# A change to a kernel

A Trainium2 kernel in Tile. Each change is traced through the code before it is run; then its result is given, and at the end why.

## The inputs

From the reference program:

~~~python
D_MODEL = 1024
BATCH = 1
SEQ = 1024
DEPTH = 1
DEC_BATCH = 1
DEC_SEQ = 1024
PAST_LEN = 128
D_ATTN = D_MODEL // 2
ATTN_HEAD_DIM = 64
ATTN_HEADS = D_ATTN // ATTN_HEAD_DIM
DILATED_BRANCHES = ((128, 1), (512, 4), (2048, 16))
REL_BUCKETS = 32
REL_MAX_DIST = 1024
D_SSD = D_MODEL - D_ATTN
SSD_HEAD_DIM = 64
SSD_HEADS = D_SSD // SSD_HEAD_DIM
SSD_GROUPS = 2
SSD_STATE = 128
SSD_CONV = 5
SSD_CHUNK = 128
D_FF = -(-8 * D_MODEL // (3 * 256)) * 256
D_IN_PROJ = 3 * D_ATTN + 2 * D_SSD + 2 * SSD_GROUPS * SSD_STATE + 2 * SSD_HEADS
DEEPNORM_ALPHA = (2 * DEPTH) ** 0.25
DEEPNORM_BETA = (8 * DEPTH) ** -0.25
NORM_EPS = 1e-5
kernel_name = 'hymba_ssd_dilated_encoder'
_first_inputs = setup_inputs
_narrow_inputs = setup_inputs
~~~

The reference program's inputs, by name, type and shape:

~~~text
x_prompt: float32 [1, 1024, 1024]
x_sample: float32 [1, 1024, 1024]
rel_bias: float32 [32, 8]
w_in: float32 [1, 1024, 3088]
conv_w: float32 [1, 5, 1024]
conv_b: float32 [1, 1024]
dt_bias_fwd: float32 [1, 8]
dt_bias_bwd: float32 [1, 8]
a_log_fwd: float32 [1, 8]
a_log_bwd: float32 [1, 8]
d_skip: float32 [1, 8]
attn_norm_g: float32 [1, 512]
ssd_norm_g: float32 [1, 512]
w_out: float32 [1, 1024, 1024]
ln1_g: float32 [1, 1024]
ln1_b: float32 [1, 1024]
w_gate: float32 [1, 1024, 2816]
w_up: float32 [1, 1024, 2816]
w_down: float32 [1, 2816, 1024]
ln2_g: float32 [1, 1024]
ln2_b: float32 [1, 1024]
~~~

## The kernel

This version passes the check below.

~~~python
import math
from contextlib import ExitStack, contextmanager
import numpy as np
import concourse.bass as bass
import concourse.tile as tile
from concourse import mybir
F32 = mybir.dt.float32
F32R = mybir.dt.float32r
I32 = mybir.dt.int32
AF = mybir.ActivationFunctionType
ALU = mybir.AluOpType
PSUM = bass.MemoryType.PSUM
DRAM = bass.MemoryType.DRAM
P = 128
S = 1024
D = 1024
H = 8
NT = S // P
NF = 2816 // P
ALPHA = 2 ** 0.25
EPS = 1e-5
BIG = 1e30
WT = 1088
def _bucket(rel):
    half, max_exact = 16, 8
    ret = (rel > 0).astype(np.int32) * half
    n = np.abs(rel)
    large = max_exact + (np.log(np.maximum(n, 1) / max_exact)
                         / math.log(1024 / max_exact) * (half - max_exact)).astype(np.int32)
    large = np.minimum(large, half - 1)
    return ret + np.where(n < max_exact, n, large)
def _constants():
    rel1 = np.arange(384) - 127 - 64
    d = np.arange(128) - 63
    rel2 = np.concatenate([4 * d + dl for dl in range(-3, 4)])
    rels = np.concatenate([rel1, 4 * rel2, 16 * d])
    onehot = (np.arange(32)[:, None] == _bucket(rels)[None, :]).astype(np.float32)
    out = np.concatenate([np.abs(rel1) > 64, np.abs(rel2) > 64])
    mask = np.broadcast_to(np.where(out, np.float32(BIG), np.float32(0)), (8, out.size)).copy()
    i = np.arange(P)
    sq = np.concatenate([i[:, None] == i[None, :], i[:, None] <= i[None, :],
                         i[:, None] >= i[None, :], np.ones((P, P), bool)], axis=1).astype(np.float32)
    return onehot, mask, sq
def _feature_chunks(w):
    k, n = w.shape
    return np.ascontiguousarray(w.reshape(k // P, P, n // P, P).transpose(2, 1, 0, 3))
def _column_units(w, cols):
    k, n = w.shape
    return np.ascontiguousarray(w.reshape(k // P, P, n // cols, cols).transpose(2, 1, 0, 3))
def _layout(inp):
    f = {}
    x = np.stack([np.asarray(inp["x_prompt"])[0], np.asarray(inp["x_sample"])[0]])
    f["xn"] = x.reshape(2, NT, P, D)
    f["xt"] = x.reshape(2, 2, 512, 8, P).transpose(0, 1, 4, 3, 2)
    w = np.asarray(inp["w_in"])[0]
    f["w_qk"] = _feature_chunks(w[:, 0:1024])
    f["w_xbc"] = _feature_chunks(w[:, 2048:3072])
    v1 = np.concatenate([w[:, 1280:1536], w[:, 3072:3088]], axis=1)
    f["w_v0"] = _column_units(w[:, 1024:1280], 256)
    f["w_v1"] = _column_units(v1, 272)
    f["w_z"] = _column_units(w[:, 1536:2048], 256)
    f["w_o"] = _column_units(np.asarray(inp["w_out"])[0], 256)
    f["w_g"] = _feature_chunks(np.asarray(inp["w_gate"])[0])
    f["w_u"] = _feature_chunks(np.asarray(inp["w_up"])[0])
    f["w_d"] = np.asarray(inp["w_down"])[0].reshape(NF, P, D)
    cw = np.concatenate([np.asarray(inp["conv_w"])[0], np.asarray(inp["conv_b"])], axis=0)
    f["convwb"] = cw.reshape(6, 8, P).transpose(2, 1, 0)
    f["dtp"] = np.concatenate([np.asarray(inp["dt_bias_fwd"])[0], np.asarray(inp["dt_bias_bwd"])[0],
                               np.asarray(inp["a_log_fwd"])[0], np.asarray(inp["a_log_bwd"])[0],
                               np.asarray(inp["d_skip"])[0]]).reshape(1, 40)
    f["g_att"] = np.asarray(inp["attn_norm_g"])[0].reshape(4, P).T
    f["g_ssd"] = np.asarray(inp["ssd_norm_g"])
    f["ln"] = np.stack([np.asarray(inp[n])[0] for n in ("ln1_g", "ln1_b", "ln2_g", "ln2_b")])
    f["relb"] = np.asarray(inp["rel_bias"])
    f["onehot"], f["bmask"], f["sq"] = _constants()
    return {n: np.ascontiguousarray(a) for n, a in f.items()}
class Layer:
    def __init__(self, tc, ins, outs, dbg):
        self.tc, self.nc, self.i, self.outs, self.dbg = tc, tc.nc, ins, outs, dbg
        self.n = 0
        self.streams = {}
    @contextmanager
    def stream(self, name, start):
        tc = self.tc
        old = tc.cur_priority
        tc.cur_priority = self.streams.get(name, start)
        yield
        self.streams[name] = tc.cur_priority
        tc.cur_priority = old
    def nm(self, s):
        self.n += 1
        return f"{s}_{self.n}"
    def bank(self, tag, shape=(P, 512)):
        return self.ps.tile(list(shape), F32, tag=tag, name=self.nm(tag))
    def t(self, pool, shape, tag, dtype=F32, bufs=None):
        kw = {} if bufs is None else {"bufs": bufs}
        return pool.tile(list(shape), dtype, tag=tag, name=self.nm(tag), **kw)
    def dump(self, name, ap, src):
        if self.dbg and name in self.dbg:
            self.nc.sync.dma_start(self.dbg[name] if ap is None else ap(self.dbg[name]), src)
    def split(self, hi, lo, raw, lo_engine):
        nc = self.nc
        nc.scalar.copy(hi, raw)
        lo_engine.tensor_tensor(lo, raw, hi.bitcast(F32), op=ALU.subtract)
    def weight(self, src, cols, eng=None):
        nc, n = self.nc, src.shape[1]
        raw = self.t(self.wp, [P, WT], "raw", bufs=3)
        hi = self.t(self.wp, [P, WT], "wsp", F32R)
        lo = self.t(self.wp, [P, WT], "wsp", F32R)
        v = lambda a: a[:, 0:n * cols].rearrange("p (a b) -> p a b", b=cols)
        nc.sync.dma_start(v(raw), src)
        self.split(hi[:, 0:n * cols], lo[:, 0:n * cols], raw[:, 0:n * cols], eng or nc.gpsimd)
        return v(hi), v(lo)
    def mm3(self, out, lhs, rhs, first, last):
        mm = self.nc.tensor.matmul
        mm(out, lhs[0], rhs[0], start=first, stop=False)
        mm(out, lhs[1], rhs[0], start=False, stop=False)
        mm(out, lhs[0], rhs[1], start=False, stop=last)
    def rsqrt(self, y, v, pool, n):
        ve = self.nc.vector
        s = self.t(pool, [P, n], "rs_i", I32, bufs=2)
        a = self.t(pool, [P, n], "rs_t", bufs=2)
        ve.tensor_scalar(s, v.bitcast(I32), 1, None, op0=ALU.logical_shift_right)
        ve.tensor_scalar(y.bitcast(I32), s, -1, 0x5F3759DF, op0=ALU.mult, op1=ALU.add)
        for _ in range(3):
            ve.tensor_tensor(a, y, y, op=ALU.mult)
            ve.scalar_tensor_tensor(a, a, -0.5, v, op0=ALU.mult, op1=ALU.mult)
            ve.scalar_tensor_tensor(y, a, 1.5, y, op0=ALU.add, op1=ALU.mult)
    def setup(self):
        nc, i, c = self.nc, self.i, self.cp
        sq = self.t(c, [P, 4 * P], "sq")
        nc.sync.dma_start(sq, i["sq"])
        self.ident, self.low, self.upp, self.ones = (sq[:, k * P:(k + 1) * P] for k in range(4))
        cw = self.t(c, [P, 8, 6], "convwb")
        nc.sync.dma_start(cw, i["convwb"])
        nc.vector.tensor_scalar(cw, cw, 0.5, None, op0=ALU.mult)
        self.cw = cw
        dtp = self.t(c, [P, 40], "dtp")
        nc.sync.dma_start(dtp, i["dtp"][0].partition_broadcast(P))
        self.dtp = dtp
        nc.scalar.activation(dtp[:, 16:32], dtp[:, 16:32], AF.Exp)
        ga = self.t(c, [P, 4], "gatt")
        nc.sync.dma_start(ga, i["g_att"])
        self.ga = ga
        gs = self.t(c, [P, 512], "gssd")
        nc.sync.dma_start(gs, i["g_ssd"][0].partition_broadcast(P))
        self.gs = gs
    def bias_tables(self):
        nc, i = self.nc, self.i
        self.tabD = self.dr.tile([P, H, 3, 256], F32, tag="tabD", name="tabD")
        d1 = self.dr.tile([H, P * 384], F32, tag="d1", name="d1")
        d2 = self.dr.tile([H, 7, 64 * P], F32, tag="d2", name="d2")
        with self.tc.tile_pool(name="tables", bufs=1) as p:
            rb = self.t(p, [32, H], "rb")
            nc.sync.dma_start(rb, i["relb"])
            oh = self.t(p, [32, 1408], "oh")
            nc.sync.dma_start(oh, i["onehot"])
            mk = self.t(p, [H, 1280], "mk")
            nc.sync.dma_start(mk, i["bmask"])
            tv = self.t(p, [H, 1408], "tv")
            for a in range(0, 1408, 512):
                b = min(a + 512, 1408)
                ps = self.bank("L")
                nc.tensor.matmul(ps[0:H, 0:b - a], rb, oh[:, a:b], start=True, stop=True)
                nc.vector.tensor_scalar(tv[:, a:b], ps[0:H, 0:b - a], -1.0, None, op0=ALU.mult)
            nc.vector.tensor_tensor(tv[:, 0:1280], tv[:, 0:1280], mk, op=ALU.add)
            n2 = tv[:, 384 + 3 * P:384 + 4 * P]
            n3 = tv[:, 1280:1408]
            mn = self.t(p, [H, P], "mn")
            e2 = self.t(p, [H, P], "e2")
            e3 = self.t(p, [H, P], "e3")
            nc.vector.tensor_tensor(mn, n2, n3, op=ALU.min)
            nc.vector.tensor_tensor(e2, mn, n2, op=ALU.subtract)
            nc.vector.tensor_tensor(e3, mn, n3, op=ALU.subtract)
            nc.scalar.activation(e2, e2, AF.Exp)
            nc.scalar.activation(e3, e3, AF.Exp)
            nc.vector.tensor_tensor(e2, e2, e3, op=ALU.add)
            nc.scalar.activation(e2, e2, AF.Ln)
            nc.vector.tensor_tensor(n2, mn, e2, op=ALU.subtract)
            nc.sync.dma_start(d1.rearrange("h (c k) -> h c k", k=384),
                              tv[:, 0:384].unsqueeze(1).broadcast_to([H, P, 384]))
            for k in range(7):
                nc.sync.dma_start(d2[:, k].rearrange("h (c k) -> h c k", k=P),
                                  tv[:, 384 + k * P:384 + (k + 1) * P].unsqueeze(1).broadcast_to([H, 64, P]))
        nc.sync.dma_start(self.tabD[:, :, 0, :],
                          d1[:, 127:127 + P * 383].rearrange("h (q r) -> q h r", r=383)[:, :, 0:256])
        for cp in range(2):
            for cq in range(2):
                for ck in range(4):
                    dl = ck - (2 * cp + cq) + 3
                    nc.sync.dma_start(
                        self.tabD[cq * 64:cq * 64 + 64, :, 1 + cp, ck * 64:ck * 64 + 64],
                        d2[:, dl, 63:63 + 64 * 127].rearrange("h (j r) -> j h r", r=127)[:, :, 0:64])
    def load_x(self, s):
        nc = self.nc
        self.x = []
        for h in range(2):
            hi = self.t(self.act, [P, 8, 512], "act", F32R)
            lo = self.t(self.act, [P, 8, 512], "act", F32R)
            for k in range(0, 8, 2):
                raw = self.t(self.wp, [P, WT], "raw", bufs=3)
                r = raw[:, 0:1024].rearrange("p (a b) -> p a b", b=512)
                nc.sync.dma_start(r, self.i["xt"][s, h, :, k:k + 2])
                self.split(hi[:, k:k + 2], lo[:, k:k + 2], r, nc.vector)
            self.x.append((hi, lo))
    def proj_feature(self, src, evac):
        w = self.weight(src, P)
        for h in range(2):
            ps = self.bank("mm")
            for k in range(8):
                self.mm3(ps, [a[:, k] for a in w], [a[:, k] for a in self.x[h]], k == 0, k == 7)
            evac(h, ps)
    def proj_token(self, src, cols, evac):
        w = [self.weight(src[:, 4 * a:4 * a + 4], cols) for a in range(2)]
        for T in range(NT):
            ps = self.bank("mm")[:, 0:cols]
            sl = slice((T % 4) * P, (T % 4) * P + P)
            for k in range(8):
                self.mm3(ps, [a[:, k, sl] for a in self.x[T // 4]],
                         [a[:, k % 4] for a in w[k // 4]], k == 0, k == 7)
            evac(T, ps)
    def proj_v(self, s, u):
        nc = self.nc
        def evac(T, ps):
            vs = self.t(self.sm, [P, 256], "vs", bufs=2)
            nc.scalar.copy(vs, ps[:, 0:256])
            nc.sync.dma_start(self.vD[T * P:(T + 1) * P, u * 256:u * 256 + 256], vs)
            if u == 1:
                nc.vector.tensor_tensor(self.dt[:, :, T, :], ps[:, 256:272].rearrange("p (d h) -> p d h", h=H),
                                        self.dtp[:, 0:16].rearrange("p (d h) -> p d h", h=H), op=ALU.add)
        src = self.i["w_v%d" % u][0]
        self.proj_token(src, 256 + 16 * u, evac)
    def conv_chunk(self, ci, p):
        nc = self.nc
        raw = self.t(p, [P, S + 4], "craw", bufs=2)
        nc.gpsimd.memset(raw[:, 0:2], 0.0)
        nc.gpsimd.memset(raw[:, S + 2:S + 4], 0.0)
        self.proj_feature(self.i["w_xbc"][ci],
                          lambda h, ps: nc.scalar.copy(raw[:, 2 + 512 * h:514 + 512 * h], ps))
        w = lambda k: self.cw[:, ci, k:k + 1]
        acc = self.t(p, [P, S], "cacc", bufs=2)
        nc.vector.tensor_scalar(acc, raw[:, 0:S], w(0), w(5), op0=ALU.mult, op1=ALU.add)
        for k in range(1, 5):
            nc.vector.scalar_tensor_tensor(acc, raw[:, k:k + S], w(k), acc, op0=ALU.mult, op1=ALU.add)
        th = self.t(p, [P, S], "cth", bufs=2)
        nc.scalar.activation(th, acc, AF.Tanh)
        dst = th if ci < 4 else self.bct[:, ci - 4]
        nc.vector.scalar_tensor_tensor(dst, th, 1.0, acc, op0=ALU.add, op1=ALU.mult)
        if ci < 6:
            for a in range(2):
                ps = self.bank("PT")
                for T in range(4):
                    nc.tensor.transpose(ps[:, T * P:(T + 1) * P],
                                        dst[:, (4 * a + T) * P:(4 * a + T + 1) * P], self.ident)
                out = self.xtok[:, 4 * a:4 * a + 4, ci * P:(ci + 1) * P] if ci < 4 else \
                    self.btok[:, 4 * a:4 * a + 4, (ci - 4) * P:(ci - 3) * P]
                nc.scalar.copy(out, ps.rearrange("p (a b) -> p a b", b=P))
    def ssd_scalars(self, p):
        nc, ve, ac = self.nc, self.nc.vector, self.nc.scalar
        fl = lambda a: a.rearrange("p d c h -> p (d c h)")
        sh = [P, 2, NT, H]
        mk = lambda n: self.t(p, sh, n)
        dt = self.dt
        e, z, w, r = mk("sp_e"), mk("sp_z"), mk("sp_w"), mk("sp_r")
        x = fl(dt)
        ac.activation(fl(e), x, AF.Abs)
        ac.activation(fl(e), fl(e), AF.Exp, scale=-1.0)
        ve.tensor_scalar(fl(r), fl(e), 2.0, None, op0=ALU.add)
        ve.reciprocal(fl(r), fl(r))
        ve.tensor_tensor(fl(z), fl(e), fl(r), op=ALU.mult)
        ve.tensor_tensor(fl(w), fl(z), fl(z), op=ALU.mult)
        ve.tensor_scalar(fl(r), fl(w), 2.0 / 19, None, op0=ALU.mult)
        for n in range(17, 1, -2):
            ve.scalar_tensor_tensor(fl(r), fl(r), 2.0 / n, fl(w), op0=ALU.add, op1=ALU.mult)
        ve.scalar_tensor_tensor(fl(r), fl(r), 2.0, fl(z), op0=ALU.add, op1=ALU.mult)
        ve.scalar_tensor_tensor(fl(dt), x, 0.0, fl(r), op0=ALU.max, op1=ALU.add)
        da, cum, ws, cd, ec = e, mk("cum"), mk("ws"), mk("cd"), mk("ec")
        for d in range(2):
            ve.tensor_tensor(da[:, d], dt[:, d],
                             self.dtp[:, 16 + 8 * d:24 + 8 * d].unsqueeze(1).broadcast_to([P, NT, H]), op=ALU.mult)
        ps = self.bank("L")
        nc.tensor.matmul(ps[:, 0:64], self.low, da[:, 0].rearrange("p c h -> p (c h)"), start=True, stop=True)
        nc.tensor.matmul(ps[:, 64:128], self.upp, da[:, 1].rearrange("p c h -> p (c h)"), start=True, stop=True)
        nc.tensor.matmul(ps[:, 128:256], self.ones, fl(da), start=True, stop=True)
        ve.tensor_copy(fl(cum), ps[:, 0:128])
        ac.activation(fl(cd), ps[:, 128:256], AF.Exp, scale=-1.0)
        ac.activation(fl(ec), fl(cum), AF.Exp, scale=-1.0)
        ve.tensor_tensor(fl(ws), ps[:, 128:256], fl(cum), op=ALU.subtract)
        ve.tensor_scalar(fl(ws), fl(ws), 0.0, None, op0=ALU.max)
        ac.activation(fl(ws), fl(ws), AF.Exp, scale=-1.0)
        ve.tensor_tensor(fl(ws), fl(ws), fl(dt), op=ALU.mult)
        pt = self.bank("PT")
        nc.tensor.transpose(pt[:, 0:P], fl(cum), self.ident)
        ct = self.t(p, [P, P], "ct")
        ve.tensor_copy(ct, pt[:, 0:P])
        cumD = self.dr.tile([2, NT, H, P], F32, tag="cumD", name=self.nm("cumD"))
        nc.sync.dma_start(cumD.rearrange("d c h q -> (d c h) q"), ct)
        self.cum, self.ws, self.cd, self.ec, self.cumD = cum, ws, cd, ec, cumD
        nf = mk("nf")
        ve.tensor_scalar(fl(nf), fl(cum), -1.0, None, op0=ALU.mult)
        self.ncum = nf
    def hb(self, a):
        return a.unsqueeze(2).broadcast_to([P, H, 64])
    def ssd_state(self, d, c, p):
        nc = self.nc
        xw = self.t(p, [P, 512], "t2k")
        nc.gpsimd.tensor_tensor(xw.rearrange("p (h e) -> p h e", e=64),
                                self.xtok[:, c].rearrange("p (h e) -> p h e", e=64),
                                self.hb(self.ws[:, d, c]), op=ALU.mult)
        ps = self.bank("PT")
        for g in range(2):
            nc.tensor.matmul(ps[:, g * 256:g * 256 + 256], self.btok[:, c, g * P:(g + 1) * P],
                             xw[:, g * 256:g * 256 + 256], start=True, stop=True)
        return ps
    def ssd(self, p):
        nc, ve = self.nc, self.nc.vector
        h64 = lambda a: a.rearrange("p (h e) -> p h e", e=64)
        prevb = self.t(self.act, [P, NT, 512], "act")
        for c in range(NT - 1, 0, -1):
            ps = self.ssd_state(1, c, p)
            if c == NT - 1:
                ve.tensor_copy(prevb[:, c - 1], ps)
            else:
                tm = self.t(p, [P, 512], "t2k")
                nc.gpsimd.tensor_tensor(h64(tm), h64(prevb[:, c]), self.hb(self.cd[:, 1, c]), op=ALU.mult)
                ve.tensor_tensor(prevb[:, c - 1], ps, tm, op=ALU.add)
        sf = None
        for c in range(NT):
            tok = slice(c * P, (c + 1) * P)
            yd = self.bank("PV")
            for g in range(2):
                ar = self.t(p, [P, 2, 4, P], "arow", bufs=2)
                for d in range(2):
                    nc.sync.dma_start(ar[:, d], self.cumD[d, c, 4 * g:4 * g + 4, :].partition_broadcast(P))
                cb = self.bank("L")[:, 0:P]
                nc.tensor.matmul(cb, self.bct[:, g, tok], self.bct[:, 2 + g, tok], start=True, stop=True)
                cbm = self.t(p, [P, 2, P], "cbm", bufs=2)
                ve.tensor_tensor(cbm[:, 0], cb, self.low, op=ALU.mult)
                ve.tensor_tensor(cbm[:, 1], cb, self.upp, op=ALU.mult)
                e = self.t(p, [P, 4, P], "t2k")
                w = self.t(p, [P, 4, P], "t2k")
                for j in range(4):
                    h = 4 * g + j
                    nc.scalar.activation(e[:, j], ar[:, 0, j], AF.Relu, bias=self.ncum[:, 0, c, h:h + 1])
                    ve.scalar_tensor_tensor(e[:, j], ar[:, 1, j], self.ncum[:, 1, c, h:h + 1], e[:, j],
                                            op0=ALU.add, op1=ALU.max)
                    nc.scalar.mul(w[:, j], cbm[:, 0], self.dt[:, 0, c, h:h + 1])
                    ve.scalar_tensor_tensor(w[:, j], cbm[:, 1], self.dt[:, 1, c, h:h + 1], w[:, j],
                                            op0=ALU.mult, op1=ALU.add)
                nc.scalar.activation(e, e, AF.Exp, scale=-1.0)
                ve.tensor_tensor(w, w, e, op=ALU.mult)
                for j in range(4):
                    h = 4 * g + j
                    nc.tensor.matmul(yd[:, h * 64:h * 64 + 64], w[:, j], self.xtok[:, c, h * 64:h * 64 + 64],
                                     start=True, stop=True)
            u = self.t(p, [P, 512], "t2k")
            nc.gpsimd.tensor_tensor(h64(u), h64(self.xtok[:, c]), self.hb(self.dtp[:, 32:40]), op=ALU.mult)
            if c < NT - 1:
                pst = self.ssd_state(0, c, p)
            for d, st in ((0, sf), (1, prevb[:, c] if c < NT - 1 else None)):
                if st is None:
                    continue
                yo = self.bank("L")
                for g in range(2):
                    nc.tensor.matmul(yo[:, g * 256:g * 256 + 256], self.bct[:, 2 + g, tok],
                                     st[:, g * 256:g * 256 + 256], start=True, stop=True)
                tm = self.t(p, [P, 512], "t2k")
                ve.tensor_tensor(h64(tm), h64(yo), self.hb(self.ec[:, d, c]), op=ALU.mult)
                nc.gpsimd.tensor_tensor(u, u, tm, op=ALU.add)
            ve.tensor_tensor(self.xtok[:, c], yd, u, op=ALU.add)
            if c < NT - 1:
                sn = self.t(p, [P, 512], "sf", bufs=2)
                if sf is None:
                    ve.tensor_copy(sn, pst)
                else:
                    tm = self.t(p, [P, 512], "t2k")
                    nc.gpsimd.tensor_tensor(h64(tm), h64(sf), self.hb(self.cd[:, 0, c]), op=ALU.mult)
                    ve.tensor_tensor(sn, pst, tm, op=ALU.add)
                sf = sn
    def gate_y(self, p):
        nc, ve = self.nc, self.nc.vector
        for u in range(2):
            def evac(T, ps):
                th = self.t(p, [P, 256], "zth", bufs=2)
                y = self.xtok[:, T, u * 256:u * 256 + 256]
                nc.scalar.activation(th, ps, AF.Tanh, scale=0.5)
                ve.scalar_tensor_tensor(th, th, 1.0, ps, op0=ALU.add, op1=ALU.mult)
                ve.scalar_tensor_tensor(y, th, 0.5, y, op0=ALU.mult, op1=ALU.mult)
                if u == 1:
                    sq = self.t(self.wp, [P, WT], "wsp")[:, 0:512]
                    nc.scalar.activation(sq, self.xtok[:, T], AF.Square, accum_out=self.ss[:, 8 + T:9 + T])
            self.proj_token(self.i["w_z"][u], 256, evac)
        self.rms_scale(8)
    def rms_scale(self, a):
        v = self.t(self.sm, [P, 8], "ssv", bufs=2)
        self.nc.vector.tensor_scalar(v, self.ss[:, a:a + 8], 1.0 / 512, EPS, op0=ALU.mult, op1=ALU.add)
        self.rsqrt(self.rr[:, a:a + 8], v, self.sm, 8)
    def mix_y(self):
        nc = self.nc
        hi = self.t(self.act, [P, 4, S], "act", F32R)
        lo = self.t(self.act, [P, 4, S], "act", F32R)
        for T in range(NT):
            y = self.xtok[:, T]
            nc.gpsimd.tensor_tensor(y, y, self.gs, op=ALU.mult)
            self.to_features(hi, lo, y, T)
        return hi, lo
    def mix_a(self):
        nc, ve = self.nc, self.nc.vector
        hi = self.t(self.act, [P, 4, S], "act", F32R)
        lo = self.t(self.act, [P, 4, S], "act", F32R)
        for h in range(2):
            sl = slice(h * 512, h * 512 + 512)
            for c in range(4):
                src = self.oT[:, c, sl]
                nc.scalar.mul(hi[:, c, sl], src, self.ga[:, c:c + 1])
                ve.scalar_tensor_tensor(lo[:, c, sl], src, self.ga[:, c:c + 1], hi[:, c, sl].bitcast(F32),
                                        op0=ALU.mult, op1=ALU.subtract)
        self.rms_scale(0)
        return hi, lo
    def proj_qk(self, c):
        nc = self.nc
        for k in range(2):
            nat = self.t(self.wp, [P, WT], "wsp")[:, 0:S]
            sc = -0.125 if k == 0 else 1.0
            self.proj_feature(self.i["w_qk"][4 * k + c],
                              lambda h, ps: nc.scalar.mul(nat[:, h * 512:h * 512 + 512], ps, sc))
            nc.sync.dma_start(self.qkD[k, c], nat)
    def qk_pair(self, c, p):
        nc = self.nc
        out = []
        for k in range(2):
            nat = self.t(p, [P, S], "qkn", bufs=2)
            nc.sync.dma_start(nat, self.qkD[k, c])
            per = self.t(p, [P, S], "qkp", bufs=2)
            for u in range(4):
                nc.gpsimd.tensor_copy(per[:, u * 256:u * 256 + 256].rearrange("p (c j) -> p c j", j=64),
                                      nat.rearrange("p (j c u) -> p u c j", c=4, u=4)[:, u])
            out += [nat, per]
        return out
    def attention_pair(self, c, p, vt):
        nc, ve = self.nc, self.nc.vector
        qn, qp, kn, kp = self.qk_pair(c, p)
        tab = self.t(p, [P, 2, 3, 256], "tab", bufs=1)
        nc.sync.dma_start(tab, self.tabD[:, 2 * c:2 * c + 2])
        st = self.t(p, [P, 2, 2, 2, NT], "st", bufs=2)
        o = self.oT[:, c]
        o23 = self.t(p, [P, S], "o23", bufs=1)
        for br in range(2):
            for T0 in range(0, NT, 2):
                if T0 % 4 == 0:
                    pv = self.bank("PV")
                win = []
                for T in (T0, T0 + 1):
                    if br == 0:
                        lo, hi = max(0, T * P - 64), min(S, T * P + 192)
                        win.append((lo, hi, lo - (T * P - 64), 0, ((T - 1) % 8, T)))
                    else:
                        u = T // 2
                        win.append((u * 256, u * 256 + 256, 0, 1 + T % 2, (8 + 2 * u, 9 + 2 * u)))
                q, kk = (qn, kn) if br == 0 else (qp, kp)
                PTs = []
                lgs = [self.bank("L") for _ in range(2)]
                for t, (lo, hi, ko, ti, sl) in enumerate(win):
                    for h in range(2):
                        hp = slice(h * 64, h * 64 + 64)
                        T, n, x = T0 + t, hi - lo, t * 256 + ko
                        nc.tensor.matmul(lgs[h][:, x:x + n], q[hp, T * P:(T + 1) * P], kk[hp, lo:hi],
                                         start=True, stop=True)
                for h in range(2):
                    lg = lgs[h]
                    pr = self.t(p, [P, 512], "prob", bufs=3)
                    for t, (lo, hi, ko, ti, sl) in enumerate(win):
                        T, n, x = T0 + t, hi - lo, t * 256 + ko
                        w = pr[:, x:x + n]
                        m = st[:, br, 0, h, T:T + 1]
                        ve.tensor_tensor_reduce(w, lg[:, x:x + n], tab[:, h, ti, ko:ko + n], 1.0, 3e38,
                                                ALU.add, ALU.min, accum_out=m)
                        nc.scalar.activation(w, w, AF.Exp, bias=m, scale=-1.0, accum_out=st[:, br, 1, h, T:T + 1])
                        if n < 256:
                            z = t * 256 if ko else t * 256 + n
                            nc.gpsimd.memset(pr[:, z:z + 64], 0.0)
                    pt = self.bank("PT")
                    for j in range(4):
                        nc.tensor.transpose(pt[:, j * P:(j + 1) * P], pr[:, j * P:(j + 1) * P], self.ident)
                    PT = self.t(p, [P, 512], "pt", bufs=2)
                    if h == 0:
                        nc.scalar.copy(PT, pt)
                    else:
                        ve.tensor_copy(PT, pt)
                    PTs.append(PT)
                for t in range(2):
                    for ch in range(2):
                        for h in range(2):
                            x = (c % 2) * P + h * 64
                            nc.tensor.matmul(pv[h * 64:h * 64 + 64, ((T0 + t) % 4) * P:((T0 + t) % 4) * P + P],
                                             vt[:, win[t][4][ch], x:x + 64],
                                             PTs[h][:, (2 * t + ch) * P:(2 * t + ch + 1) * P],
                                             start=(ch == 0), stop=(ch == 1))
                if T0 % 4 == 2:
                    if br == 0:
                        nc.scalar.copy(o[:, (T0 - 2) * P:(T0 + 2) * P], pv)
                    else:
                        ov = o23.rearrange("p (j c u) -> p u c j", c=4, u=4)
                        for u2 in range(2):
                            ve.tensor_copy(ov[:, T0 // 2 - 1 + u2],
                                           pv[:, u2 * 256:u2 * 256 + 256].rearrange("p (c j) -> p c j", j=64))
        ps = self.bank("PT")
        nc.tensor.transpose(ps[0:64, 0:P], st.rearrange("p a b h t -> p (a b h t)"), self.ident)
        stT = self.t(p, [64, P], "stT", bufs=1)
        ve.tensor_copy(stT, ps[0:64, 0:P])
        sD = self.dr.tile([2, 2, 2, S], F32, tag="sD", name=self.nm("sD"), bufs=2)
        nc.sync.dma_start(sD.rearrange("a b h (t q) -> (a b h t) q", q=P), stT)
        m4 = self.t(p, [32, 4, 64], "m4", bufs=1)
        for k in range(2):
            nc.sync.dma_start(m4[:, k], sD[0, k].rearrange("h (s r) -> (h s) r", r=64))
            for h in range(2):
                src = sD[1, k, h].rearrange("(w s j) -> s w j", w=16, j=4)
                nc.sync.dma_start(m4[h * 16:h * 16 + 16, 2 + k].rearrange("s (w j) -> s w j", j=4), src)
        pm = lambda a: a.rearrange("s (u c j) -> s j c u", u=4, c=4)
        nt = lambda a: a.rearrange("s (j c u) -> s j c u", c=4, u=4)
        w4 = self.t(p, [32, 4, 64], "w4", bufs=1)
        m23, d23, e1, e2 = (w4[:, k] for k in range(4))
        for b in range(4):
            ve.tensor_copy(nt(m23)[:, b], pm(m4[:, 2])[:, b])
            ve.tensor_copy(nt(d23)[:, b], pm(m4[:, 3])[:, b])
        ve.tensor_tensor(e1, m4[:, 0], m23, op=ALU.min)
        ve.tensor_tensor(e2, e1, m23, op=ALU.subtract)
        ve.tensor_tensor(e1, e1, m4[:, 0], op=ALU.subtract)
        nc.scalar.activation(w4[:, 2:4], w4[:, 2:4], AF.Exp)
        ve.tensor_tensor(m23, e1, m4[:, 1], op=ALU.mult)
        ve.tensor_tensor(d23, e2, d23, op=ALU.mult)
        ve.tensor_tensor(m23, m23, d23, op=ALU.add)
        ve.reciprocal(m23, m23)
        ve.tensor_tensor(e1, e1, m23, op=ALU.mult)
        ve.tensor_tensor(e2, e2, m23, op=ALU.mult)
        wD = self.dr.tile([2, 2, S], F32, tag="wD", name=self.nm("wD"), bufs=2)
        nc.sync.dma_start(wD.rearrange("b h (s r) -> (h s) b r", r=64), w4[:, 2:4])
        wb = []
        for b in range(2):
            w = self.t(self.wp, [P, WT], "wsp")[:, 0:S]
            for h in range(2):
                nc.sync.dma_start(w[h * 64:h * 64 + 64], wD[b, h].partition_broadcast(64))
            wb.append(w)
        ve.tensor_tensor(o, o, wb[0], op=ALU.mult)
        nc.gpsimd.tensor_tensor(o23, o23, wb[1], op=ALU.mult)
        nc.gpsimd.tensor_tensor(o, o, o23, op=ALU.add)
        sq = wb[0]
        nc.scalar.activation(sq, o, AF.Square)
        pq = self.bank("L")
        for T in range(NT):
            nc.tensor.matmul(pq[:, T:T + 1], sq[:, T * P:(T + 1) * P], self.ones[:, 0:1], start=True, stop=True)
        if c == 0:
            ve.tensor_copy(self.ss[:, 0:8], pq[:, 0:8])
        else:
            ve.tensor_tensor(self.ss[:, 0:8], self.ss[:, 0:8], pq[:, 0:8], op=ALU.add)
    def load_v(self, hf):
        nc = self.nc
        vt = self.t(self.act, [P, 16, 256], "act")
        v = self.vD[:, hf * 256:hf * 256 + 256]
        nc.sync.dma_start(vt[:, 0:7], v[64:960].rearrange("(t p) n -> p t n", p=P))
        nc.sync.dma_start(vt[0:64, 7], v[960:1024])
        nc.sync.dma_start(vt[64:128, 7], v[0:64])
        pm = v.rearrange("(j c e u) n -> e j u c n", c=2, e=2, u=4)
        for e in range(2):
            for u in range(4):
                nc.sync.dma_start(vt[e * 64:e * 64 + 64, 8 + 2 * u:10 + 2 * u], pm[e, :, u])
        return vt
    def to_features(self, hi, lo, src, T):
        nc = self.nc
        ps = self.bank("PT")
        for k in range(4):
            nc.tensor.transpose(ps[:, k * P:(k + 1) * P], src[:, k * P:(k + 1) * P], self.ident)
        v = ps.rearrange("p (a b) -> p a b", b=P)
        sl = slice(T * P, (T + 1) * P)
        nc.scalar.copy(hi[:, :, sl], v)
        nc.vector.tensor_tensor(lo[:, :, sl], v, hi[:, :, sl].bitcast(F32), op=ALU.subtract)
    def layer_norm(self, y, p):
        ve = self.nc.vector
        bs = self.t(p, [P, 2, 6], "bs", bufs=2)
        mv = self.t(p, [P, 2], "mv", bufs=2)
        rs = self.t(p, [P, 1], "rs", bufs=2)
        for k in range(2):
            ve.bn_stats(bs[:, k], y[:, k * 512:k * 512 + 512])
        ve.bn_aggr(mv, bs.rearrange("p a b -> p (a b)"))
        ve.tensor_scalar(mv[:, 1:2], mv[:, 1:2], EPS, None, op0=ALU.add)
        self.rsqrt(rs, mv[:, 1:2], p, 1)
        ve.scalar_tensor_tensor(mv[:, 0:1], mv[:, 0:1], -1.0, rs, op0=ALU.mult, op1=ALU.mult)
        self.nc.scalar.activation(y, y, AF.Identity, bias=mv[:, 0:1], scale=rs)
    def ln_params(self, pool, k, tag):
        out = []
        for j in range(2):
            t = self.t(pool, [P, WT], tag)[:, 0:D]
            self.nc.sync.dma_start(t, self.i["ln"][2 * k + j].partition_broadcast(P))
            out.append(t)
        return out
    def out_half(self, a, mix, tiles, eng):
        nc, ve = self.nc, self.nc.vector
        for n in range(4):
            w = self.weight(self.i["w_o"][n][:, 4 * a:4 * a + 4], 256, eng[n % 2])
            for T in tiles:
                ps = self.bank("mm")[:, 0:256]
                for k in range(4):
                    self.mm3(ps, [m[:, k, T * P:(T + 1) * P] for m in mix], [m[:, k] for m in w], k == 0, k == 3)
                y = self.acc[T // 4][:, T % 4, n * 256:n * 256 + 256]
                ve.scalar_tensor_tensor(y, ps, self.rr[:, 8 * a + T:8 * a + T + 1], y, op0=ALU.mult, op1=ALU.add)
    def residual(self, s):
        nc = self.nc
        self.acc = []
        for h in range(2):
            acc = self.t(self.act, [P, 4, D], "act")
            self.acc.append(acc)
            for T in range(4):
                nc.sync.dma_start(acc[:, T], self.i["xn"][s, 4 * h + T])
                nc.scalar.mul(acc[:, T], acc[:, T], ALPHA)
    def out_proj(self, mix, p):
        nc, ve = self.nc, self.nc.vector
        g, b = self.ln_params(p, 0, "ln1")
        self.x = []
        for h in range(2):
            self.out_half(0, mix, range(4 * h, 4 * h + 4), (ve, nc.gpsimd))
            hi = self.t(self.act, [P, 8, 512], "act", F32R)
            lo = self.t(self.act, [P, 8, 512], "act", F32R)
            self.x.append((hi, lo))
            for T in range(4):
                y = self.acc[h][:, T]
                self.layer_norm(y, p)
                nc.gpsimd.tensor_tensor(y, y, g, op=ALU.mult)
                nc.gpsimd.tensor_tensor(y, y, b, op=ALU.add)
                for k in range(2):
                    self.to_features(hi[:, 4 * k:4 * k + 4], lo[:, 4 * k:4 * k + 4], y[:, k * 512:k * 512 + 512], T)
    def ffn(self, s, p):
        nc, ve = self.nc, self.nc.vector
        for f0 in list(range(0, NF - 4, 2)) + [NF - 4]:
            G = 4 if f0 == NF - 4 else 2
            hid = []
            for f in range(f0, f0 + G):
                wg = self.weight(self.i["w_g"][f], P)
                wu = self.weight(self.i["w_u"][f], P)
                hi = self.t(p, [P, S], "hid", F32R, bufs=8)
                lo = self.t(p, [P, S], "hid", F32R, bufs=8)
                hid.append((hi, lo))
                for h in range(2):
                    pg, pu = self.bank("mm"), self.bank("L")
                    for k in range(8):
                        self.mm3(pg, [a[:, k] for a in wg], [a[:, k] for a in self.x[h]], k == 0, k == 7)
                    for k in range(8):
                        self.mm3(pu, [a[:, k] for a in wu], [a[:, k] for a in self.x[h]], k == 0, k == 7)
                    t = self.t(p, [P, 512], "ht", bufs=3)
                    sl = slice(h * 512, h * 512 + 512)
                    nc.scalar.activation(t, pg, AF.Tanh, scale=0.5)
                    ve.scalar_tensor_tensor(t, t, 1.0, pg, op0=ALU.add, op1=ALU.mult)
                    ve.scalar_tensor_tensor(t, t, 0.5, pu, op0=ALU.mult, op1=ALU.mult)
                    self.split(hi[:, sl], lo[:, sl], t, nc.gpsimd)
            wd = [self.weight(self.i["w_d"][f].unsqueeze(1), D) for f in range(f0, f0 + G)]
            last = f0 + G >= NF
            if last:
                g2, b2 = self.ln_params(self.wp, 1, "wsp")
            for T in range(NT):
                y = self.acc[T // 4][:, T % 4]
                for n in range(2):
                    ps = self.bank("PT" if n == 0 else "PV")
                    for j in range(G):
                        self.mm3(ps, [a[:, T * P:(T + 1) * P] for a in hid[j]],
                                 [a[:, 0, n * 512:n * 512 + 512] for a in wd[j]], j == 0, j == G - 1)
                    yn = y[:, n * 512:n * 512 + 512]
                    if f0 == 0:
                        ve.scalar_tensor_tensor(yn, yn, ALPHA, ps, op0=ALU.mult, op1=ALU.add)
                    else:
                        ve.tensor_tensor(yn, ps, yn, op=ALU.add)
                if last:
                    self.layer_norm(y, p)
                    nc.gpsimd.tensor_tensor(y, y, g2, op=ALU.mult)
                    nc.gpsimd.tensor_tensor(y, y, b2, op=ALU.add)
                    nc.sync.dma_start(self.outs[s][T * P:(T + 1) * P], y)
    def sequence(self, s):
        tc, base = self.tc, (s + 1) * 1000000
        fill = lambda: self.stream(f"fill{s}", base + 200000)
        attend = lambda: self.stream(f"att{s}", base + 100000)
        close = lambda: self.stream(f"close{s}", base + 300000)
        tc.cur_priority = base
        self.vD = self.dr.tile([S, 512], F32, tag="vD", name=self.nm("vD"), bufs=2)
        self.qkD = self.dr.tile([2, 4, P, S], F32, tag="qkD", name=self.nm("qkD"), bufs=2)
        self.ss = self.t(self.sm, [P, 16], "ss", bufs=2)
        self.rr = self.t(self.sm, [P, 16], "rr", bufs=2)
        self.load_x(s)
        self.xtok = self.t(self.act, [P, NT, 512], "act")
        self.bct = self.t(self.act, [P, 4, S], "act")
        with tc.tile_pool(name=f"mid{s}", bufs=1) as mid:
            self.dt = self.t(mid, [P, 2, NT, H], "dt")
            self.btok = self.t(mid, [P, NT, 256], "btok")
            self.proj_v(s, 1)
            with tc.tile_pool(name=f"conv{s}", bufs=2) as p:
                for ci in range(8):
                    self.conv_chunk(ci, p)
            if s == 0:
                self.bias_tables()
            with fill():
                self.proj_v(s, 0)
                for c in range(4):
                    self.proj_qk(c)
            with tc.tile_pool(name=f"ssd{s}", bufs=6) as p:
                self.ssd_scalars(mid)
                self.ssd(p)
        self.dump("y", lambda a: a[s].rearrange("(t p) n -> p t n", p=P), self.xtok)
        with tc.tile_pool(name=f"att{s}", bufs=4) as p:
            with fill():
                self.gate_y(p)
                self.dump("yg", lambda a: a[s].rearrange("(t p) n -> p t n", p=P), self.xtok)
            with attend():
                self.oT = self.t(self.act, [P, 4, S], "act")
                for c in range(4):
                    if c % 2 == 0:
                        vt = self.load_v(c // 2)
                    self.attention_pair(c, p, vt)
                    if c == 2:
                        with fill():
                            mix = self.mix_y()
                            self.residual(s)
                            self.out_half(1, mix, range(NT), (self.nc.gpsimd, self.nc.gpsimd))
                self.dump("oT", lambda a: a[s].rearrange("(t p) n -> p t n", p=P), self.oT)
                mix = self.mix_a()
        with close():
            with tc.tile_pool(name=f"out{s}", bufs=2) as p:
                self.out_proj(mix, p)
                for h in range(2):
                    self.dump("x1", lambda a: a[s, h * 512:h * 512 + 512].rearrange("(t p) n -> p t n", p=P),
                              self.acc[h])
            with tc.tile_pool(name=f"ffn{s}", bufs=2) as p:
                self.ffn(s, p)
    def run(self):
        tc = self.tc
        with ExitStack() as st:
            pool = lambda n, b, **k: st.enter_context(tc.tile_pool(name=n, bufs=b, **k))
            self.cp = pool("const", 1)
            self.sm = pool("small", 1)
            self.act = pool("act", 7)
            self.wp = pool("weights", 8)
            self.dr = pool("dram", 1, space=DRAM)
            self.ps = st.enter_context(tc.tile_pool(name="psum", bufs=2, space=PSUM))
            _bank = self.bank
            bufs = {"mm": 3, "L": 2, "PT": 2, "PV": 1}
            self.bank = lambda tag, shape=(P, 512): self.ps.tile(list(shape), F32, tag=tag, name=self.nm(tag),
                                                                 bufs=bufs[tag])
            self.setup()
            for s in range(2):
                self.sequence(s)
def _build(nc, arrays, dbg=None):
    ins = {n: nc.dram_tensor("in_" + n, a.shape, F32, kind="ExternalInput").ap() for n, a in arrays.items()}
    outs = [nc.dram_tensor(f"out_{s}", (S, D), F32, kind="ExternalOutput").ap() for s in range(2)]
    dbg = {n: nc.dram_tensor("dbg_" + n, sh, F32, kind="ExternalOutput").ap() for n, sh in (dbg or {}).items()}
    with tile.TileContext(nc) as tc:
        Layer(tc, ins, outs, dbg).run()
def kernel(**inputs):
    import concourse.bacc as bacc
    from concourse.bass_utils import run_bass_kernel_spmd
    nc = bacc.Bacc("TRN2", target_bir_lowering=False, num_devices=1)
    arrays = _layout(inputs)
    _build(nc, arrays)
    r = run_bass_kernel_spmd(nc, [{"in_" + n: a for n, a in arrays.items()}], core_ids=[0])
    return tuple(r.results[0][f"out_{s}"].reshape(1, S, D) for s in range(2))
~~~

## The check

Each version is built for the chip and then run in the instruction-level simulator with its race detector on. The run must end, and the outputs must be finite and agree with the reference within bounds. A version can fail by a data race, a semaphore race, a deadlock, NaN or inf, wrong values, a read of memory that it has not written, or a refusal by the build. The simulator fills memory that was never written with NaN and refuses most reads of bytes that still belong to an earlier tile. Tile gives a tile its slot at its first write; tiles of one tag take their slots in the order in which the code first writes them, while other ready work may be reordered; a deadlock over slots is found when the kernel is built.

## Change 1, to the kernel above

~~~diff
--- before.py
+++ after.py
@@ -20,7 +20,7 @@
 ALPHA = 2 ** 0.25
 EPS = 1e-5
 BIG = 1e30
-WT = 1088
+WT = 1024
 def _bucket(rel):
     half, max_exact = 16, 8
     ret = (rel > 0).astype(np.int32) * half
@@ -142,9 +142,6 @@
         ga = self.t(c, [P, 4], "gatt")
         nc.sync.dma_start(ga, i["g_att"])
         self.ga = ga
-        gs = self.t(c, [P, 512], "gssd")
-        nc.sync.dma_start(gs, i["g_ssd"][0].partition_broadcast(P))
-        self.gs = gs
     def bias_tables(self):
         nc, i = self.nc, self.i
         self.tabD = self.dr.tile([P, H, 3, 256], F32, tag="tabD", name="tabD")
@@ -211,25 +208,29 @@
                 self.mm3(ps, [a[:, k] for a in w], [a[:, k] for a in self.x[h]], k == 0, k == 7)
             evac(h, ps)
     def proj_token(self, src, cols, evac):
-        w = [self.weight(src[:, 4 * a:4 * a + 4], cols) for a in range(2)]
+        g = WT // cols
+        w = [self.weight(src[:, a:min(a + g, 8)], cols) for a in range(0, 8, g)]
         for T in range(NT):
             ps = self.bank("mm")[:, 0:cols]
             sl = slice((T % 4) * P, (T % 4) * P + P)
             for k in range(8):
                 self.mm3(ps, [a[:, k, sl] for a in self.x[T // 4]],
-                         [a[:, k % 4] for a in w[k // 4]], k == 0, k == 7)
+                         [a[:, k % g] for a in w[k // g]], k == 0, k == 7)
             evac(T, ps)
     def proj_v(self, s, u):
         nc = self.nc
+        stage = []
         def evac(T, ps):
-            vs = self.t(self.sm, [P, 256], "vs", bufs=2)
-            nc.scalar.copy(vs, ps[:, 0:256])
-            nc.sync.dma_start(self.vD[T * P:(T + 1) * P, u * 256:u * 256 + 256], vs)
+            if T % 4 == 0:
+                stage.append(self.t(self.sm, [P, WT], "stg", bufs=2).rearrange("p (t n) -> p t n", n=256))
+            nc.scalar.copy(stage[-1][:, T % 4], ps[:, 0:256])
+            if T % 4 == 3:
+                nc.sync.dma_start(self.vD[(T - 3) * P:(T + 1) * P, u * 256:u * 256 + 256]
+                                  .rearrange("(t p) n -> p t n", p=P), stage[-1])
             if u == 1:
                 nc.vector.tensor_tensor(self.dt[:, :, T, :], ps[:, 256:272].rearrange("p (d h) -> p d h", h=H),
                                         self.dtp[:, 0:16].rearrange("p (d h) -> p d h", h=H), op=ALU.add)
-        src = self.i["w_v%d" % u][0]
-        self.proj_token(src, 256 + 16 * u, evac)
+        self.proj_token(self.i["w_v%d" % u][0], 256 + 16 * u, evac)
     def conv_chunk(self, ci, p):
         nc = self.nc
         raw = self.t(p, [P, S + 4], "craw", bufs=2)
@@ -381,13 +382,13 @@
         nc, ve = self.nc, self.nc.vector
         for u in range(2):
             def evac(T, ps):
-                th = self.t(p, [P, 256], "zth", bufs=2)
+                th = self.t(self.sm, [P, WT], "stg", bufs=2)[:, 0:256]
                 y = self.xtok[:, T, u * 256:u * 256 + 256]
                 nc.scalar.activation(th, ps, AF.Tanh, scale=0.5)
                 ve.scalar_tensor_tensor(th, th, 1.0, ps, op0=ALU.add, op1=ALU.mult)
                 ve.scalar_tensor_tensor(y, th, 0.5, y, op0=ALU.mult, op1=ALU.mult)
                 if u == 1:
-                    sq = self.t(self.wp, [P, WT], "wsp")[:, 0:512]
+                    sq = self.t(self.sm, [P, WT], "stg", bufs=2)[:, 0:512]
                     nc.scalar.activation(sq, self.xtok[:, T], AF.Square, accum_out=self.ss[:, 8 + T:9 + T])
             self.proj_token(self.i["w_z"][u], 256, evac)
         self.rms_scale(8)
@@ -399,10 +400,12 @@
         nc = self.nc
         hi = self.t(self.act, [P, 4, S], "act", F32R)
         lo = self.t(self.act, [P, 4, S], "act", F32R)
+        gs = self.t(self.sm, [P, WT], "stg", bufs=2)[:, 0:512]
+        nc.sync.dma_start(gs, self.i["g_ssd"][0].partition_broadcast(P))
         for T in range(NT):
             y = self.xtok[:, T]
-            nc.gpsimd.tensor_tensor(y, y, self.gs, op=ALU.mult)
-            self.to_features(hi, lo, y, T)
+            nc.gpsimd.tensor_tensor(y, y, gs, op=ALU.mult)
+            self.to_features(hi, lo, y, T, "mm")
         return hi, lo
     def mix_a(self):
         nc, ve = self.nc, self.nc.vector
@@ -420,7 +423,7 @@
     def proj_qk(self, c):
         nc = self.nc
         for k in range(2):
-            nat = self.t(self.wp, [P, WT], "wsp")[:, 0:S]
+            nat = self.t(self.sm, [P, WT], "stg", bufs=2)
             sc = -0.125 if k == 0 else 1.0
             self.proj_feature(self.i["w_qk"][4 * k + c],
                               lambda h, ps: nc.scalar.mul(nat[:, h * 512:h * 512 + 512], ps, sc))
@@ -491,7 +494,7 @@
                 for t in range(2):
                     for ch in range(2):
                         for h in range(2):
-                            x = (c % 2) * P + h * 64
+                            x = h * 64
                             nc.tensor.matmul(pv[h * 64:h * 64 + 64, ((T0 + t) % 4) * P:((T0 + t) % 4) * P + P],
                                              vt[:, win[t][4][ch], x:x + 64],
                                              PTs[h][:, (2 * t + ch) * P:(2 * t + ch + 1) * P],
@@ -535,16 +538,14 @@
         ve.tensor_tensor(e2, e2, m23, op=ALU.mult)
         wD = self.dr.tile([2, 2, S], F32, tag="wD", name=self.nm("wD"), bufs=2)
         nc.sync.dma_start(wD.rearrange("b h (s r) -> (h s) b r", r=64), w4[:, 2:4])
-        wb = []
-        for b in range(2):
-            w = self.t(self.wp, [P, WT], "wsp")[:, 0:S]
+        for b, eng in ((1, nc.gpsimd), (0, ve)):
+            w = self.t(p, [P, S], "wb", bufs=1)
             for h in range(2):
                 nc.sync.dma_start(w[h * 64:h * 64 + 64], wD[b, h].partition_broadcast(64))
-            wb.append(w)
-        ve.tensor_tensor(o, o, wb[0], op=ALU.mult)
-        nc.gpsimd.tensor_tensor(o23, o23, wb[1], op=ALU.mult)
+            y = o23 if b else o
+            eng.tensor_tensor(y, y, w, op=ALU.mult)
         nc.gpsimd.tensor_tensor(o, o, o23, op=ALU.add)
-        sq = wb[0]
+        sq = o23
         nc.scalar.activation(sq, o, AF.Square)
         pq = self.bank("L")
         for T in range(NT):
@@ -553,10 +554,10 @@
             ve.tensor_copy(self.ss[:, 0:8], pq[:, 0:8])
         else:
             ve.tensor_tensor(self.ss[:, 0:8], self.ss[:, 0:8], pq[:, 0:8], op=ALU.add)
-    def load_v(self, hf):
-        nc = self.nc
-        vt = self.t(self.act, [P, 16, 256], "act")
-        v = self.vD[:, hf * 256:hf * 256 + 256]
+    def load_v(self, c):
+        nc = self.nc
+        vt = self.vt[:, c % 2]
+        v = self.vD[:, c * P:(c + 1) * P]
         nc.sync.dma_start(vt[:, 0:7], v[64:960].rearrange("(t p) n -> p t n", p=P))
         nc.sync.dma_start(vt[0:64, 7], v[960:1024])
         nc.sync.dma_start(vt[64:128, 7], v[0:64])
@@ -565,9 +566,9 @@
             for u in range(4):
                 nc.sync.dma_start(vt[e * 64:e * 64 + 64, 8 + 2 * u:10 + 2 * u], pm[e, :, u])
         return vt
-    def to_features(self, hi, lo, src, T):
-        nc = self.nc
-        ps = self.bank("PT")
+    def to_features(self, hi, lo, src, T, tag="PT"):
+        nc = self.nc
+        ps = self.bank(tag)
         for k in range(4):
             nc.tensor.transpose(ps[:, k * P:(k + 1) * P], src[:, k * P:(k + 1) * P], self.ident)
         v = ps.rearrange("p (a b) -> p a b", b=P)
@@ -617,7 +618,7 @@
         g, b = self.ln_params(p, 0, "ln1")
         self.x = []
         for h in range(2):
-            self.out_half(0, mix, range(4 * h, 4 * h + 4), (ve, nc.gpsimd))
+            self.out_half(0, mix, range(4 * h, 4 * h + 4), (ve, ve))
             hi = self.t(self.act, [P, 8, 512], "act", F32R)
             lo = self.t(self.act, [P, 8, 512], "act", F32R)
             self.x.append((hi, lo))
@@ -654,7 +655,8 @@
             wd = [self.weight(self.i["w_d"][f].unsqueeze(1), D) for f in range(f0, f0 + G)]
             last = f0 + G >= NF
             if last:
-                g2, b2 = self.ln_params(self.wp, 1, "wsp")
+                gb = self.t(self.act, [P, 2, D], "act")
+                nc.sync.dma_start(gb, self.i["ln"][2:4].partition_broadcast(P))
             for T in range(NT):
                 y = self.acc[T // 4][:, T % 4]
                 for n in range(2):
@@ -669,8 +671,8 @@
                         ve.tensor_tensor(yn, ps, yn, op=ALU.add)
                 if last:
                     self.layer_norm(y, p)
-                    nc.gpsimd.tensor_tensor(y, y, g2, op=ALU.mult)
-                    nc.gpsimd.tensor_tensor(y, y, b2, op=ALU.add)
+                    ve.tensor_tensor(y, y, gb[:, 0], op=ALU.mult)
+                    nc.gpsimd.tensor_tensor(y, y, gb[:, 1], op=ALU.add)
                     nc.sync.dma_start(self.outs[s][T * P:(T + 1) * P], y)
     def sequence(self, s):
         tc, base = self.tc, (s + 1) * 1000000
@@ -683,6 +685,8 @@
         self.ss = self.t(self.sm, [P, 16], "ss", bufs=2)
         self.rr = self.t(self.sm, [P, 16], "rr", bufs=2)
         self.load_x(s)
+        if s == 0:
+            self.setup()
         self.xtok = self.t(self.act, [P, NT, 512], "act")
         self.bct = self.t(self.act, [P, 4, S], "act")
         with tc.tile_pool(name=f"mid{s}", bufs=1) as mid:
@@ -708,11 +712,10 @@
                 self.dump("yg", lambda a: a[s].rearrange("(t p) n -> p t n", p=P), self.xtok)
             with attend():
                 self.oT = self.t(self.act, [P, 4, S], "act")
+                self.vt = self.t(self.act, [P, 2, 16, P], "act")
                 for c in range(4):
-                    if c % 2 == 0:
-                        vt = self.load_v(c // 2)
-                    self.attention_pair(c, p, vt)
-                    if c == 2:
+                    self.attention_pair(c, p, self.load_v(c))
+                    if c == 0:
                         with fill():
                             mix = self.mix_y()
                             self.residual(s)
@@ -734,14 +737,13 @@
             self.cp = pool("const", 1)
             self.sm = pool("small", 1)
             self.act = pool("act", 7)
-            self.wp = pool("weights", 8)
+            self.wp = pool("weights", 7)
             self.dr = pool("dram", 1, space=DRAM)
             self.ps = st.enter_context(tc.tile_pool(name="psum", bufs=2, space=PSUM))
             _bank = self.bank
-            bufs = {"mm": 3, "L": 2, "PT": 2, "PV": 1}
+            bufs = {"mm": 2, "L": 2, "PT": 2, "PV": 2}
             self.bank = lambda tag, shape=(P, 512): self.ps.tile(list(shape), F32, tag=tag, name=self.nm(tag),
                                                                  bufs=bufs[tag])
-            self.setup()
             for s in range(2):
                 self.sequence(s)
 def _build(nc, arrays, dbg=None):
~~~

### Trace

1. The hunks, in order.
- `WT` goes from 1088 to 1024: tags `raw`, `wsp`, `ln1` and the new `stg`.
- `setup` loses the constant `gssd`.
- `proj_token` splits the weights by `g = WT // cols`.
- `proj_v` stages four T per tile in `stg` (pool `small`, 2 bufs) and stores with one DMA.
- `gate_y` moves `th` and `sq` to `stg`.
- `mix_y` loads `gs` into `stg` and transposes through bank tag `mm`.
- `proj_qk` moves `nat` to `stg`.
- `attention_pair` takes `x = h * 64`, uses one `wb` buffer, and puts the squares into `o23`.
- `load_v(c)` fills one half of `self.vt`.
- `to_features` gets a tag argument.
- `out_proj` runs the low split on `ve` only.
- `ffn` moves the last norm's parameters to an `act` tile; one multiply moves to `ve`.
- `sequence` calls `setup` after `load_x` and runs the mix after c == 0.
- `run` sets `weights` to 7 bufs and the banks to mm 2, L 2, PT 2, PV 2.

2. `WT`: does any view exceed 1024 columns? `proj_feature` uses 8*128 = 1024. `w_o` uses 4*256 = 1024, `w_d` 1*1024. For 272 columns g = 3, so the chunks are [0:3], [3:6] and [6:8], at most 816 columns. k = 0 reads w[0][0], k = 4 reads w[1][1], k = 7 reads w[2][1], which exists because the last chunk has two entries. For 256 columns g = 4, as before. Closed by `a[:, k % g]`.

3. `proj_token` slots: three weights of hi and lo are 6 `wsp` tiles, all needed through T = 7. Seven slots hold six. That fits.

4. `proj_v`: T = 0 appends a tile, T = 0..3 fill all 1024 columns, T = 3 stores rows 0 to 511. T = 7 stores rows 512 to 1023. `vD` is covered and every byte of the stage is written before the DMA. The `dt` read still takes `ps[:, 256:272]`.

5. `setup` order: who writes `dtp` and `cw` before their first read? `self.setup()` stands before `proj_v(s, 1)` and `conv_chunk`, and `load_x` uses none of its tiles. `self.ident` is likewise set before its first transpose.

6. `stg` rotation: in `gate_y` the `th` of T is last read by the `y` update, and `sq` has one write and no reader. With u = 1 the tags alternate th, sq, th, sq, each freed by work that depends on no later `stg` tile. `gs` is held through the eight multiplies in `mix_y`; those need `xtok` and nothing else from the tag. No cycle here.

7. Attention. `load_v(c)` takes `self.vD[:, c * P:(c + 1) * P]`, so head h sits at columns h*64 of the half, matching `x = h * 64`. For c = 2 the half written at c = 0 is rewritten; it is the same tile, so Tile's access tracking orders that write after the c = 0 matmuls. All 16 blocks are filled: 0 to 6, both halves of 7, and 8 to 15. The `wb` loop multiplies `o23` first, then reuses the one slot for `o`. `sq = o23` is overwritten only after `o` has added it, an ordering tracked on the tile.

8. `act`, seven slots: x takes 4, `xtok`, `bct` and `prevb` 3. `vt` and `oT` follow the release of `bct` and `prevb`; mix hi and lo and the two `acc` tiles follow the release of x, after `gate_y`. `mix_a` then needs two of `vt`, `xtok` and the first mix, all finished by then. In `ffn` x takes 4 and `acc` 2, so `gb` is the seventh. `gb` is [P, 2, 1024], 8 KiB inside a 16 KiB slot, and is filled whole by its DMA. These close.

9. PSUM: 2+2+2+2 = 8 banks. `to_features` with tag `mm` and the second PV bank fit.

10. Space: `wp` goes from 11*4352 to 10*4096 bytes (-6912), `gssd` -2048, `stg` against `vs` +6144. In the attention scope `wb` adds 4096 and `zth` gives back 2048. The net is negative in every scope, so space does not refuse it.

11. `weights` at 7: which code holds the most `wsp` tiles at once? `out_half` holds 2 per n, the gate and up pair 4. Then `wd = [self.weight(self.i["w_d"][f].unsqueeze(1), D) for f in range(f0, f0 + G)]`. NF = 22, so f0 runs 0, 2, ..., 16 and finally 18. For f0 = 0 and f0 = 8, G = 2 gives 4 tiles. For f0 = 18, `G = 4 if f0 == NF - 4 else 2` gives four weights, each with hi and lo of tag `wsp`: 8 tiles against 7 slots. `raw` has its own tag and its own 3 bufs, so it lends nothing.

12. Can the eighth tile, lo of wd[3], get a slot before it is needed? The tiles are first written hi0, lo0, hi1, lo1, hi2, lo2, hi3, lo3. The first seven occupy every slot once the wg and wu tiles are freed. lo3 needs one of them released, and a release follows all of a tile's accessors. hi0 is read by `mm3` with j = 0 for every T from 0 to 7 and both n; the other six are read over the same range.

At T = 0, n = 0 the chain over j = 0..3 ends with `mm(out, lhs[0], rhs[1], ...)` on wd[3], which reads lo3. So the first group cannot finish without lo3.

13. Could the scheduler run the other groups' j = 0..2 matmuls ahead to free hi0? Each group holds its own bank: n = 0 uses PT and n = 1 PV, two banks each. T = 0 and T = 1 fill all four. T = 2 needs a PT bank that is freed only after T = 0's evacuation into `yn`, which waits for j = 3 and lo3. So hi0's read at T = 7 is never reached: lo3 waits for hi0's release, and that waits for lo3. The cycle is independent of schedule. The old pool held exactly 8. Moving `g2` and `b2` to `act` removed only the ninth and tenth tiles, whose late arrival blocked no matmul.

14. Remaining: the multiply of `y` by `gb[:, 0]` on `ve` has two fp32 SBUF inputs, both starting at partition 0, so the Trainium skill's Vector engine page, which ties its hang to inputs in different quadrants, gives no hazard. `out_half` with `ve` only changes the engine of an SBUF subtract.

15. Weighing: the data paths, `stg` rotation, `act` counts and banks all close. The one fault is the last feed-forward group of sequence 0, which needs eight live `wsp` tiles from seven slots. It is certain on every schedule, and a slot deadlock is found when the kernel is built, before any value is computed. The forecast is a deadlock.

Verdict before the run: it deadlocks (chance of passing: 3 in 100).

### Result

The version deadlocked.

~~~text
DeadlockException: Deadlock detected!
Tile wsp_1469_10149 (needed by I-10152, InstTensorTensor from kernel.py::104) is waiting for a slot of tag 'wsp' of pool 'weights' (bufs=7); all of that tag's slots are held by wsp_1459_10130, wsp_1460_10131, wsp_1462_10136, wsp_1463_10137, wsp_1465_10142, wsp_1466_10143, wsp_1468_10148.
Tile PT_1485_10261 (needed by I-10262, InstMatmult from kernel.py::116) is waiting for a slot of tag 'PT' of pool 'psum' (bufs=2); all of that tag's slots are held by PT_1471_10155, PT_1478_10208.
Tile PV_1486_10275 (needed by I-10276, InstMatmult from kernel.py::116) is waiting for a slot of tag 'PV' of pool 'psum' (bufs=2); all of that tag's slots are held by PV_1472_10169, PV_1479_10222.
Tile raw_1553_10639 (needed by I-10642, InstDMACopy from kernel.py::111) is waiting for a slot of tag 'raw' of pool 'weights' (bufs=3); all of that tag's slots are held by raw_1467_10147, raw_1547_10627, raw_1550_10633.
If the tiles on a line above must be live at the same time, raise bufs= for their tag or give some of them another tag.
  line 760, in kernel: _build(nc, arrays)
  line 753, in _build: with tile.TileContext(nc) as tc:
~~~

## Trying a fix

Steps 11 to 13 found it: `wsp_1469`, written by an InstTensorTensor, is the low part of the fourth `w_d` weight, and the seven holders `wsp_1459` to `wsp_1468` fill bufs=7. An eighth slot costs 4096 bytes; ending with pairs needs four.

~~~diff
--- before.py
+++ after.py
@@ -632,6 +632,6 @@
     def ffn(self, s, p):
         nc, ve = self.nc, self.nc.vector
-        for f0 in list(range(0, NF - 4, 2)) + [NF - 4]:
-            G = 4 if f0 == NF - 4 else 2
+        for f0 in range(0, NF, 2):
+            G = 2
             hid = []
             for f in range(f0, f0 + G):
~~~

With NF = 22, f0 runs 0 to 20, covers every feature chunk once, and holds four `w_d` tiles in seven slots. `last` becomes true at f0 = 20. No tile grows, so the space total stays; an eighth slot would bring the attention scope to about 214832 bytes against about 212,800. The sum now reaches `y` in one more rounded step, which is negligible. A value or slot fault elsewhere in change 1 is the remaining risk, and looks small. Chance of passing: 88 in 100.

The patched version passed the check.

The run confirms that pairs to the end cure the fault, and that change 1 passes with seven `wsp` slots; the patched version was not run on a chip. It gives up the group of four: the last four chunks are now summed into `y` in two steps. The space total for an eighth slot was not tested by a run. Groups of three would need six `w_d` tiles, which seven slots hold by count. Change 1's other hunks passed together, none alone.

## Why change 1 failed

Tiles that must be live together need as many slots. The code sets both sides: the reads in `mm3` keep every part of the group's `wd` live until its last T, and the `bufs` of the pool gives the slots. The passing kernel had `pool("weights", 8)`, exactly enough for its largest group, so its last `lo` could get a slot without the release of any other `wd` tile of the group.

On a chip. The build stops while the instructions are being ordered, so no program exists and nothing reaches a chip.

The trace in hindsight. Steps 11 to 13 decided it, and the message shows the same holders, with PT and PV blocking the way ahead.

Step 6 is off in "the tags alternate": all these tiles share the one tag `stg`, and it is the tiles that alternate.

The patched version's pass agrees with the space, `stg` and bank steps in the simulator.

To carry over. When a change lowers a pool's `bufs` or enlarges a group, count for each tag the largest set of tiles that must be live together, in the odd last group too. Tiles that one accumulation reads and a later one reads again are such a set, unless free PSUM banks let the later ones run ahead far enough to release a tile.
